# A change to a kernel

A Trainium2 kernel in Tile for eight cores. Each change is traced through the code before it is run; then its result is given, and at the end why.

## The inputs

From the reference program:

~~~python
D_MODEL = 4096
BATCH = 1
SEQ = 256
DEPTH = 1
POOL_WINDOWS = (2, 4, 8, 16)
POOL_GROUPS = 4
POOL_WIDTH = D_MODEL // 2
POOL_GROUP_DIM = POOL_WIDTH // POOL_GROUPS
HEAD_DIM = 128
N_Q_HEADS = D_MODEL // 256
N_KV_HEADS = N_Q_HEADS // 4
GQA_GROUP = N_Q_HEADS // N_KV_HEADS
NSA_WIDTH = N_Q_HEADS * HEAD_DIM
KV_WIDTH = N_KV_HEADS * HEAD_DIM
N_NSA_BRANCHES = 3
CMP_BLOCK = 32
CMP_STRIDE = 16
SLC_BLOCK = 64
SLC_TOPK = 16
WINDOW = 512
Q_BLOCK = 128
N_MERGE = 2
IN_WIDTHS = (POOL_WIDTH, POOL_WIDTH, NSA_WIDTH, NSA_WIDTH, KV_WIDTH, KV_WIDTH, KV_WIDTH, KV_WIDTH, KV_WIDTH, KV_WIDTH, N_NSA_BRANCHES * N_Q_HEADS, N_MERGE * D_MODEL)
IN_WIDTH = 2 * POOL_WIDTH + 2 * NSA_WIDTH + 6 * KV_WIDTH + N_NSA_BRANCHES * N_Q_HEADS + N_MERGE * D_MODEL
EPS = 1e-6
NEG_INF = -1e30
FORCED_SCORE = 1e6
kernel_name = 'hybrid_pool_nsa_gated_trunk'
_drawn_inputs = setup_float32
def setup_float32(seed: int = 0) -> dict:
    key = jax.random.key(0)
    ks = jax.random.split(key, 16)
    def nrm(k, shape, s):
        return jax.random.normal(k, shape, jnp.float32) * s
    return {
        'x': nrm(ks[0], (BATCH, SEQ, D_MODEL), 1.0),
        'norm_g': 1.0 + nrm(ks[1], (DEPTH, D_MODEL), 0.02),
        'w_in': nrm(ks[2], (DEPTH, D_MODEL, IN_WIDTH), D_MODEL ** -0.5),
        'merge_bias': nrm(ks[3], (DEPTH, N_MERGE, D_MODEL), 0.01),
        'pool_w': nrm(ks[4], (DEPTH, POOL_GROUPS, POOL_GROUP_DIM, POOL_GROUP_DIM), POOL_GROUP_DIM ** -0.5),
        'pool_scale': 1.0 + nrm(ks[5], (DEPTH, POOL_WIDTH), 0.1),
        'q_norm_g': 1.0 + nrm(ks[6], (DEPTH, HEAD_DIM), 0.02),
        'k_norm_g': 1.0 + nrm(ks[7], (DEPTH, N_NSA_BRANCHES, HEAD_DIM), 0.02),
        'cmp_pe': nrm(ks[8], (DEPTH, 2, CMP_BLOCK, HEAD_DIM), 0.1),
        'cmp_w1': nrm(ks[9], (DEPTH, 2, CMP_BLOCK * HEAD_DIM, HEAD_DIM), (CMP_BLOCK * HEAD_DIM) ** -0.5),
        'cmp_b1': nrm(ks[10], (DEPTH, 2, HEAD_DIM), 0.01),
        'cmp_w2': nrm(ks[11], (DEPTH, 2, HEAD_DIM, HEAD_DIM), HEAD_DIM ** -0.5),
        'w_pool_up': nrm(ks[12], (DEPTH, POOL_WIDTH, D_MODEL), POOL_WIDTH ** -0.5),
        'w_nsa_up': nrm(ks[13], (DEPTH, NSA_WIDTH, D_MODEL), NSA_WIDTH ** -0.5),
        'w_out': nrm(ks[14], (DEPTH, D_MODEL, D_MODEL), D_MODEL ** -0.5),
    }
def setup_float32(seed=0):
    import zlib
    import numpy as np
    out = dict(_drawn_inputs(seed))
    spreads = {}
    factors = {'norm_g': 6.14,
     'merge_bias': 36.201,
     'q_norm_g': 8.0,
     'k_norm_g': 8.0,
     'cmp_pe': 6.917,
     'cmp_b1': 27.772}
    for name, (base, spread) in spreads.items():
        noise = np.random.default_rng([zlib.crc32(name.encode()), seed]).standard_normal(out[name].shape)
        drawn = base * np.exp(spread * noise) if base else spread * noise
        out[name] = jnp.asarray(drawn.astype(out[name].dtype))
    for name, factor in factors.items():
        out[name] = (out[name] * factor).astype(out[name].dtype)
    return out
def setup_inputs():
    return {k: jnp.asarray(v).astype(jnp.bfloat16) for k, v in setup_float32(0).items()}
~~~

## The kernel

This version passes the check below. Parts that the changes do not touch are left out, as marked.

~~~python
from contextlib import ExitStack
import ml_dtypes
import numpy as np
from concourse import bass, mybir
F32 = mybir.dt.float32
F16 = mybir.dt.float16
ENG = mybir.EngineType
BF = mybir.dt.bfloat16
ALU = mybir.AluOpType
ACTF = mybir.ActivationFunctionType
AX = mybir.AxisListType
EPS = 1e-6
NEG = -1e30
T = 256
KT = 32
C_PU, C_PZ, C_Q, C_NZ, C_KV, C_G, C_M = 0, 2048, 4096, 6144, 8192, 11264, 11312
FA, FP = 3, 5
POOLF0 = 4 * FA * 128
def input_shard_spec():
    return {}
def const_tables():
    p = np.arange(128)[:, None]
    f = np.zeros((4, 128, 4 + 2 + 512 + 32 + 128 + 5), np.float32)
    for h in range(4):
        for j in range(4):
            f[h, :, j] = 2.0 ** (-8.0 * (4 * h + j + 1) / 16)
    f[:, :, 4] = (np.arange(128) >= 31)[None]
    f[:, :, 5] = 1.0
    for t in range(2):
        tok = t * 128 + p
        key = np.arange(256)[None]
        f[:, :, 6 + t * 256:6 + (t + 1) * 256] = np.where(key <= tok, key - tok, NEG)
        end = np.arange(15)[None] * 16 + 31
        f[:, :, 518 + t * 16:518 + t * 16 + 15] = np.where(end <= tok, end - tok, NEG)
    f[:, :, 550:678] = np.eye(128)
    for h in range(4):
        for i in range(5):
            f[h, :, 678 + i] = 1.0 if (h * 5 + i) // 4 in (1, 3) else 0.0
    ident = np.eye(128).astype(ml_dtypes.bfloat16)
    a = np.zeros((4, 128, 2, 256), np.float64)
    for g, w in enumerate((2, 4, 8, 16)):
        for t in range(256):
            lo = max(t + 1 - w, 0)
            for s in range(lo, t + 1):
                a[g, s % 128, s // 128, t] += 1.0 / (t + 1 - lo)
            a[g, t % 128, t // 128, t] -= 1.0
    return f, ident, a.reshape(4, 128, 512).astype(ml_dtypes.bfloat16)
def kernel(tc, ins, outs):
# ... lines 49 to 55 left out
    cf, cid, ca = const_tables()
    cf_d = nc.inline_tensor(cf, name="cf")
    cid_d = nc.inline_tensor(cid, name="cid")
    ca_d = nc.inline_tensor(ca, name="ca")
    with ExitStack() as es:
        P = es.enter_context(tc.sbuf_pool(name="main", bufs=1))
        xgT = P.tile([128, KT, T], BF, name="xgT")
        every = P.tile([128, 8, 4, T], BF, name="every")
        mine = P.tile([128, 4, T], BF, name="mine")
        yk = P.tile([128, 2 * 8 * FP * 128], BF, name="yk")
        yall = [yk[:, i * 5120:(i + 1) * 5120].rearrange("p (s a f) -> p s a f", s=8, a=FP) for i in range(2)]
        kvall = yk[:].bitcast(F16).rearrange("p (s u f) -> p s u f", s=8, u=5)
        kvunit = yk[:].bitcast(F16).rearrange("p (u f) -> p u f", u=40)
        late = xgT[:].rearrange("p a b -> p (a b)")
        ymine = [late[:, i * 640:(i + 1) * 640].rearrange("p (a b) -> p a b", a=FP) for i in range(2)]
        pg = late[:, 1280:2560].bitcast(F32).rearrange("p (a b) -> p a b", a=FP)
        xres = late[:, 2560:3584].rearrange("p (a b) -> p a b", a=2)
        osz = [(0, 0, 512), (1, 0, 256), (1, 256, 256)]
        oall = [v.rearrange("p (r f) -> p r f", r=8) for v in
                (late[:, 4096:8192], every[:].rearrange("p s a f -> p (s a f)")[:, 0:2048], every[:].rearrange("p s a f -> p (s a f)")[:, 2048:4096])]
        omine = [mine[:].rearrange("p a f -> p (a f)")[:, o:o + n] for o, n in ((0, 512), (512, 256), (768, 256))]
        kcall = P.tile([128, 8, 16], F16, name="kcall")
        kcmine = P.tile([128, 16], F16, name="kcmine")
        gvec = P.tile([32, 128], BF, name="gvec")
        gT = P.tile([128, 32], F32, name="gT")
        vecs = P.tile([128, 128], BF, name="vecs")
        vT = P.tile([128, 128], F32, name="vT")
        ident = P.tile([128, 128], BF, name="ident")
        identf = P.tile([128, 128], F32, name="identf")
        ss = P.tile([128, 2, 8], F32, name="ss")
        rstd = P.tile([128, 2], F32, name="rstd")
        rstd_bc = P.tile([128, T], F32, name="rstd_bc")
        mh = P.tile([128, 2, FP], F32, name="mh")
        th = P.tile([128, 2, FP, T], F16, name="th")
        mhalf = P.tile([128, 16], F32, name="mhalf")
        nc.vector.memset(mhalf[:], -0.5)
        nc.vector.memset(kcmine[:], 0.0)
        warm = P.tile([128, 512], BF, name="warm")
        nc.vector.memset(warm[:], 0.0)
        ones = P.tile([128, 1], BF, name="ones")
        nc.vector.memset(ones[:], 1.0)
        W = es.enter_context(tc.sbuf_pool(name="w", bufs=10))
        xc = []
        for i in range(2):
            xw = W.tile([128, 4096], BF, name="wt", tag="wt")
            xc += [xw[:, j * 1024:(j + 1) * 1024].rearrange("p (t c) -> p t c", t=2) for j in range(4)]
        def xload(c):
            nc.sync.dma_start(out=xc[c], in_=x[:, c * 512:(c + 1) * 512].rearrange("(t p) c -> p t c", p=128))
        nc.scalar.dma_start(out=gvec[:], in_=ins["norm_g"][0, :].rearrange("(k p) -> k p", p=128))
        nc.scalar.dma_start(out=ident[:], in_=cid_d[:, :])
        xload(0)
        xload(1)
        with tc.psum_pool(name="warmp", bufs=1) as WP:
            wps = WP.tile([128, 512], F32, name="wps")
            for i in range(9):
                nc.tensor.matmul(wps[:], lhsT=warm[:, 0:128], rhs=warm[:], start=True, stop=True)
        pid = nc.partition_id()
        h = pid // 2
        with tc.collective(replica_groups=[list(range(8))], sems=10,
                           shared_outs=[every[:], kcall[:], yk[:], xgT[:]]) as cc:
            s_kc, s_gp, s_kv = cc.sems[0:3]
            s_y = cc.sems[3:5]
            s_o = cc.sems[5:8]
            s_gn = cc.sems[8:10]
            def program(attn):
                nf = FA if attn else FP
                f0 = h * (FA * 128) if attn else h * (FP * 128) + POOLF0
                with ExitStack() as st:
                    S = st.enter_context(tc.sbuf_pool(name="arm", bufs=1))
                    TMP = st.enter_context(tc.sbuf_pool(name="tmp", bufs=2))
                    nmm = 4 if attn else 6
                    MM = st.enter_context(tc.psum_pool(name="mm", bufs=nmm))
                    MS = st.enter_context(tc.psum_pool(name="ms", bufs=8 - nmm))
                    st.enter_context(tc.manual_schedule(engines={ENG.PE, ENG.Activation, ENG.DVE, ENG.SP, ENG.Pool}))
                    def bank():
                        return MM.tile([128, 512], F32, name="mm", tag="mm")
                    def misc(dt=F32):
                        return MS.tile([128, 512 if dt == F32 else 1024], dt, name="ms", tag="ms")
                    gated = []
                    def wtile():
                        t = W.tile([128, 4096], BF, name="wt", tag="wt")
                        if gated:
                            gated[0] -= 1
                            if gated[0] < 0:
                                gated.clear()
                                nc.gpsimd.memset(t[:, 0:1], 0.0)
                        return t
                    def chunks(n, ncol):
                        m = 4096 // ncol
                        return [(k, min(m, n - k)) for k in range(0, n, m)]
                    def rows(src, r0, nk, c0, ncol):
                        return src[r0:r0 + nk * 128, bass.ds(c0, ncol)].rearrange("(k p) c -> p k c", p=128)
                    def wload(src, r0, c0, ncol, nk):
                        v = wtile()[:, :nk * ncol].rearrange("p (k c) -> p k c", k=nk)
                        nc.sync.dma_start(out=v, in_=rows(src, r0, nk, c0, ncol))
                        return v
                    def fill(gen, n):
                        for _ in range(n):
                            if next(gen, None) is None:
                                return
                    def drain(gen):
                        for _ in gen:
                            pass
# ... lines 159 to 171 left out
                    nc.gpsimd.dma_start(out=identf[:], in_=cf_d[0, :, 550:678])
                    if attn:
                        cst = S.tile([128, 683], F32, name="cst")
                        nc.gpsimd.dma_start(out=cst[:], in_=cf_d[bass.ds(h, 1), :, :].rearrange("o p c -> p (o c)"))
                    else:
                        am = S.tile([128, 2, 256], BF, name="am")
# ... lines 178 to 189 left out
                    def xtrans(c):
                        ps = misc(BF)
                        for k in range(4):
                            for t in range(2):
                                nc.tensor.transpose(ps[:, k * 256 + t * 128:k * 256 + t * 128 + 128], xc[c][:, t, k * 128:(k + 1) * 128], ident[:])
                        for k in range(4):
                            kt = c * 4 + k
                            if k % 2 == 0:
                                nc.vector.tensor_scalar(out=xgT[:, kt, :], in0=ps[:, k * 256:(k + 1) * 256], scalar1=gT[:, kt:kt + 1], scalar2=None, op0=ALU.mult)
                            else:
                                nc.scalar.activation(xgT[:, kt, :], ps[:, k * 256:(k + 1) * 256], ACTF.Copy, scale=gT[:, kt:kt + 1])
                    def xsq(c):
                        junk = TMP.tile([128, 1024], BF, name="junk", tag="ptb")
                        nc.scalar.activation(junk[:, 0:512], xc[c][:, 0, :], ACTF.Square, accum_out=ss[:, 0, c:c + 1])
                        junk2 = TMP.tile([128, 2, T], F32, name="junk2", tag="sb1")[:].rearrange("p a b -> p (a b)")
                        nc.vector.tensor_tensor_reduce(out=junk2, in0=xc[c][:, 1, :], in1=xc[c][:, 1, :], scale=1.0, scalar=0.0, op0=ALU.mult, op1=ALU.add, accum_out=ss[:, 1, c:c + 1])
                    def mm_t(acc, wk, kt, nb):
                        for i in range(nb):
                            nc.tensor.matmul(acc[i // 2][:, (i % 2) * 256:(i % 2) * 256 + 256], lhsT=wk[:, i * 128:(i + 1) * 128], rhs=xgT[:, kt, :],
                                             start=(kt == 0 and i % 2 == 0), stop=(kt == 31), skip_group_check=True)
                    def mm_tok(acc, wk, kt, ncol):
                        for t in range(2):
                            nc.tensor.matmul(acc[t][:, 0:ncol], lhsT=xgT[:, kt, t * 128:(t + 1) * 128], rhs=wk[:, 0:ncol], start=(kt == 0), stop=(kt == 31))
                    def half_of(acc, i):
                        return acc[i // 2][:, (i % 2) * 256:(i % 2) * 256 + 256]
                    acc = [misc(), misc()] if attn else [bank(), bank()]
                    xtrans(0)
                    xsq(0)
                    for c in range(8):
# ... lines 219 to 226 left out
                        for k in range(4):
                            kt = c * 4 + k
                            (mm_t if attn else mm_tok)(acc, wc[c // 2][:, kt % 8, :], kt, 4 if attn else 512)
                    def group_t(src, src_c, ncol, post, parts=None):
                        nb = ncol // 128
                        acc = [bank() for _ in range((nb + 1) // 2)]
# ... lines 233 to 244 left out
                    sz = S.tile([128, 4, T], F32, name="sz")
                    def post_z(i, ps):
                        zs = TMP.tile([128, T], F32, name="zs", tag="zs")
                        nc.vector.tensor_tensor(zs[:], ps, rstd_bc[:], op=ALU.mult)
                        tz = TMP.tile([128, T], F32, name="tz", tag="tz")
                        nc.scalar.activation(tz[:], zs[:], ACTF.Tanh, scale=0.5)
                        nc.vector.scalar_tensor_tensor(out=sz[:, i, :], in0=tz[:], scalar=1.0, in1=zs[:], op0=ALU.add, op1=ALU.mult)
                    rb = S.tile([128, 2, 128], F32, name="rb")
                    def rstd_calc():
                        s2 = S.tile([128, 2], F32, name="s2")
                        nc.vector.tensor_reduce(out=s2[:], in_=ss[:], axis=AX.X, op=ALU.add)
                        nc.vector.tensor_scalar(out=s2[:], in0=s2[:], scalar1=1.0 / 4096, scalar2=EPS, op0=ALU.mult, op1=ALU.add)
                        nc.gpsimd.tensor_tensor(rstd[:], s2[:], mhalf[:, 0:2], op=ALU.pow)
                        for t in range(2):
                            nc.vector.tensor_copy(rb[:, t, :], rstd[:, t:t + 1].broadcast_to([128, 128]))
                    def rstd_spread():
                        psr = misc()
                        for t in range(2):
                            nc.tensor.matmul(psr[:, t * 128:(t + 1) * 128], lhsT=rb[:, t, :], rhs=identf[:], start=True, stop=True)
                        nc.vector.tensor_copy(rstd_bc[:], psr[:, 0:256])
                    def mgroups():
                        for m in range(2):
                            def post_m(i, ps, m=m):
                                ms = TMP.tile([128, T], F32, name="ms_", tag="zs")
                                nc.vector.tensor_tensor(ms[:], ps, rstd_bc[:], op=ALU.mult)
                                nc.scalar.activation(th[:, m, i, :], ms[:], ACTF.Tanh, scale=0.5, bias=mh[:, m, i:i + 1])
                            yield from group_t(w_in, C_M + m * 4096 + f0, nf * 128, post_m)
                    def hidden(ckv):
                        Mt = S.tile([128, 32, 16], BF, name="Mt")
                        cv = ckv[:].rearrange("p (n l) -> p l n", l=16)
                        for hf in range(2):
                            nc.vector.tensor_tensor(Mt[:, hf * 16:(hf + 1) * 16, 0:15], cv[:, :, hf:hf + 15],
                                                    vT[:, V_PE + hf * 16:V_PE + hf * 16 + 16].rearrange("p (l o) -> p l o", o=1).broadcast_to([128, 16, 15]), op=ALU.add)
                        return Mt
                    def hidden_mm(Mt, w1):
                        psh = misc()
                        for l in range(32):
                            nc.tensor.matmul(psh[:, 0:15], lhsT=w1[:, l, :], rhs=Mt[:, l, 0:15], start=(l == 0), stop=(l == 31))
                        hs = S.tile([128, 16], F32, name="hs")
                        nc.vector.tensor_scalar(out=hs[:, 0:15], in0=psh[:, 0:15], scalar1=vT[:, V_B1 + ci:V_B1 + ci + 1], scalar2=None, op0=ALU.add)
                        ht = S.tile([128, 16], F32, name="ht")
                        nc.scalar.activation(ht[:, 0:15], hs[:, 0:15], ACTF.Tanh, scale=0.5)
                        nc.vector.tensor_scalar(out=ht[:, 0:15], in0=ht[:, 0:15], scalar1=0.5, scalar2=0.5, op0=ALU.mult, op1=ALU.add)
                        hid = S.tile([128, 16], BF, name="hid")
                        nc.vector.tensor_tensor(hid[:, 0:15], ht[:, 0:15], hs[:, 0:15], op=ALU.mult)
                        return hid
                    def w12():
                        w1 = wtile()[:].rearrange("p (l c) -> p l c", l=32)
                        nc.sync.dma_start(out=w1, in_=ins["cmp_w1"][0, ci].rearrange("(l p) c -> p l c", p=128))
                        w2 = S.tile([128, 128], BF, name="w2")
                        nc.sync.dma_start(out=w2[:], in_=ins["cmp_w2"][0, ci])
                        return w1, w2
                    kg = S.tile([128, 3], F32, name="kg")
                    if attn:
                        qh = S.tile([128, 4, T], BF, name="qh")
                        ql = S.tile([128, 4, T], BF, name="ql")
                        kv = S.tile([128, 5, T], F16, name="kv")
                        sq = kv[:, 0:4, :].bitcast(BF)
                        akv = [[bank(), bank()], [misc(), misc()]]
                        gt = S.tile([128, 2, 4, 3], F32, name="gt")
                        kvmine = S.tile([128, 5, 2, 128], F16, name="kvmine")
                        rstd_calc()
                        gw = S.tile([128, KT, 12], BF, name="gw")
                        nc.sync.dma_start(out=gw[:], in_=rows(w_in, 0, KT, h * 12 + C_G, 12))
                        wkv = []
                        for k0, nk in chunks(32, 652):
# ... lines 311 to 313 left out
                            wkv += [wv[:, k, :] for k in range(nk)]
                        def kvgroup():
                            for kt in range(KT):
                                for t in range(2):
                                    for i, (c0, n) in enumerate(((0, 384), (384, 268))):
                                        nc.tensor.matmul(akv[i][t][:, 0:n], lhsT=xgT[:, kt, t * 128:(t + 1) * 128], rhs=wkv[kt][:, c0:c0 + n], start=(kt == 0), stop=(kt == 31))
                                yield 1
                        def kvp(u, t):
                            return akv[0][t][:, u * 128:(u + 1) * 128] if u < 3 else akv[1][t][:, (u - 3) * 128:(u - 2) * 128]
                        for j in range(4):
                            a = half_of(acc, j)
                            nc.scalar.activation(sq[:, j, :], a, ACTF.Square)
                            nc.vector.tensor_copy(qh[:, j, :], a)
                            nc.vector.tensor_tensor(ql[:, j, :], a, qh[:, j, :], op=ALU.subtract)
                        kvg = kvgroup()
                        fill(kvg, 12)
                        rstd_spread()
                        nc.vector.tensor_scalar(out=kg[:], in0=vT[:, V_KG:V_KG + 3], scalar1=vT[:, V_QG:V_QG + 1], scalar2=None, op0=ALU.mult)
                        r2 = S.tile([128, 2], F32, name="r2")
                        nc.vector.tensor_tensor(r2[:], rstd[:], rstd[:], op=ALU.mult)
                        rh = S.tile([128, 2], F32, name="rh")
# ... lines 335 to 339 left out
                        cn = S.tile([128, 4, 2], F32, name="cn")
                        cq = S.tile([128, 4, 2], F32, name="cq")
                        def rms_coef(dst, ssq, tmp, n, mul):
                            nc.vector.tensor_tensor(tmp, ssq, r2[:].rearrange("p (o b) -> p o b", o=1).broadcast_to([128, n, 2]), op=ALU.mult)
                            nc.vector.tensor_scalar(out=tmp, in0=tmp, scalar1=1.0 / 128, scalar2=EPS, op0=ALU.mult, op1=ALU.add)
                            nc.gpsimd.tensor_tensor(dst, tmp, mhalf[:, 0:n * 2].rearrange("p (a b) -> p a b", b=2), op=ALU.pow)
                        rms_coef(cq[:], psn[:, 0:8].rearrange("p (a b) -> p a b", b=2), cn[:], 4, None)
                        nc.vector.tensor_tensor(cq[:], cq[:], rstd[:].rearrange("p (o b) -> p o b", o=1).broadcast_to([128, 4, 2]), op=ALU.mult)
                        nc.vector.tensor_scalar(out=cq[:], in0=cq[:], scalar1=128.0 ** -0.5, scalar2=None, op0=ALU.mult)
                        bias = S.tile([128, 4, 512], F32, name="bias")
                        bc = S.tile([128, 4, 32], F32, name="bc")
# ... lines 351 to 354 left out
                        ksq = S.tile([128, 5, 2], F32, name="ksq")
                        for t in range(2):
                            for i, n in ((0, 3), (1, 2)):
                                ksb = TMP.tile([128, 2, T], F32, name="ksb", tag="sb1")[:].rearrange("p a b -> p (a b)")[:, 0:n * 128]
# ... lines 359 to 363 left out
                        kn = S.tile([128, 5, 2], F32, name="kn")
                        ck = S.tile([128, 5, 2], F32, name="ck")
                        rms_coef(ck[:], ksq[:], kn[:], 5, None)
                        nc.vector.tensor_scalar(out=ck[:], in0=ck[:], scalar1=-1.0, scalar2=None, op0=ALU.add)
                        nc.vector.tensor_tensor(ck[:], ck[:], cst[:, 678:683].rearrange("p (a o) -> p a o", o=1).broadcast_to([128, 5, 2]), op=ALU.mult)
# ... lines 369 to 378 left out
                        w1, w2 = w12()
                        cc.wait_inc(s_kv, 8, acquire=[kvall])
                        cc.wait_inc(s_kc, 8, acquire=[kcall[:]])
                        kcT = S.tile([128, 1, 16], F16, name="kcT")
                        nc.vector.tensor_copy(kcT[:], kcall[:, bass.ds(h * 2 + 1, 1), :])
# ... lines 384 to 390 left out
                        identh = S.tile([128, 128], F16, name="identh")
                        nc.vector.tensor_copy(identh[:], ident[:])
                        def qk(ps, j, t, rhs):
                            nc.tensor.matmul(ps, lhsT=qh[:, j, t * 128:(t + 1) * 128], rhs=rhs, start=True, stop=False)
                            nc.tensor.matmul(ps, lhsT=ql[:, j, t * 128:(t + 1) * 128], rhs=rhs, start=False, stop=True)
# ... lines 396 to 404 left out
                        kT = S.tile([128, 2, T], F16, name="kT")
                        for i in range(2):
                            nc.vector.tensor_scalar(out=kT[:, i, :], in0=pkt[:, i * 256:(i + 1) * 256], scalar1=kg[:, 1 + i:2 + i], scalar2=None, op0=ALU.mult)
                        cvv = S.tile([128, T], BF, name="cvv")
                        nc.scalar.copy(cvv[:], pkt[:, 512:768])
                        sc = S.tile([128, 4, 2, 16], F32, name="sc")
# ... lines 411 to 415 left out
                        mc = S.tile([128, 8], F32, name="mc")
# ... lines 417 to 421 left out
                        def stA(j):
                            for t in range(2):
                                K = 128 * (t + 1)
                                ps = misc()
                                v = ps[:, 0:2 * K].rearrange("p (b k) -> p b k", b=2)
                                for b in range(2):
                                    qk(v[:, b, :], j, t, kT[:, b, 0:K])
                                sbs[j, t] = v
                        def stB1(j):
                            for t in range(2):
                                K = 128 * (t + 1)
                                sb = TMP.tile([128, 2, K], F32, name="sb", tag=f"sb{t}")
                                nc.vector.scalar_tensor_tensor(out=sb[:], in0=sbs[j, t], scalar=cq[:, j, t:t + 1],
                                                               in1=bias[:, j:j + 1, t * 256:t * 256 + K].broadcast_to([128, 2, K]), op0=ALU.mult, op1=ALU.add)
                                nm = TMP.tile([128, 2], F32, name="nm", tag=f"nm{t}")
                                nc.vector.tensor_reduce(out=nm[:], in_=sb[:], axis=AX.X, op=ALU.max, negate=True)
                                sums = TMP.tile([128, 2], F32, name="sums", tag=f"sums{t}")
                                for b in range(2):
                                    nc.scalar.activation(sb[:, b, :], sb[:, b, :], ACTF.Exp, bias=nm[:, b:b + 1], accum_out=sums[:, b:b + 1])
                                sbs[j, t] = (sb, sums)
                        def stB2(j):
                            for t in range(2):
                                K = 128 * (t + 1)
                                sb, sums = sbs[j, t]
                                nc.vector.reciprocal(sums[:], sums[:])
                                nc.vector.tensor_tensor(sums[:], sums[:], gt[:, t, j, 1:3], op=ALU.mult)
                                pb = TMP.tile([128, 2, K], BF, name="pb", tag=f"pb{t}")
                                for b in range(2):
                                    nc.vector.tensor_scalar(out=pb[:, b, :], in0=sb[:, b, :], scalar1=sums[:, b:b + 1], scalar2=None, op0=ALU.mult)
                                sbs[j, t] = pb
                        def stC(j):
                            pt = misc(BF)
                            for t in range(2):
                                pb = sbs[j, t]
                                for b in range(2):
                                    for kb_ in range(t + 1):
                                        o = b * 384 + (t * 128 if kb_ == 0 else 256)
                                        nc.tensor.transpose(pt[:, o:o + 128], pb[:, b, kb_ * 128:(kb_ + 1) * 128], ident[:])
                                nc.tensor.transpose(pt[0:15, 768 + t * 128:768 + (t + 1) * 128], pcb[:, j * 2 + t, 0:15], ident[:])
                            ptb = TMP.tile([128, 1024], BF, name="ptb", tag="ptb")
                            nc.scalar.copy(ptb[:, 0:768], pt[:, 0:768])
                            nc.scalar.copy(ptb[0:15, 768:1024], pt[0:15, 768:1024])
                            sbs[j] = ptb
                        def stD(j):
                            ptb = sbs[j]
                            po = misc()
                            nc.tensor.matmul(po[:, 0:256], lhsT=vc[0:15, :], rhs=ptb[0:15, 768:1024], start=True, stop=False)
                            for b in range(2):
                                nc.tensor.matmul(po[:, 0:256], lhsT=kv[:, 2 + 2 * b, 0:128], rhs=ptb[:, b * 384:b * 384 + 256], start=False, stop=False)
                                nc.tensor.matmul(po[:, 128:256], lhsT=kv[:, 2 + 2 * b, 128:256], rhs=ptb[:, b * 384 + 256:b * 384 + 384], start=False, stop=(b == 1))
                            nc.vector.scalar_tensor_tensor(out=mine[:, j, :], in0=po[:, 0:256], scalar=0.5, in1=sz[:, j, :], op0=ALU.mult, op1=ALU.mult)
# ... lines 473 to 477 left out
                        sm = S.tile([128, 8], F32, name="sm")
# ... lines 479 to 483 left out
                        pcb = S.tile([128, 8, 16], BF, name="pcb")
# ... lines 485 to 489 left out
                        for j in range(4):
                            stC(j)
                            if j == 0:
                                psc = misc()
                                nc.tensor.matmul(psc[0:15, 0:128], lhsT=hid[:, 0:15], rhs=w2[:], start=True, stop=True)
                                vc = S.tile([16, 128], BF, name="vc")
# ... lines 496 to 506 left out
                    else:
                        u = S.tile([128, 2, 512], BF, name="u")
# ... lines 509 to 513 left out
                        sch = S.tile([128, 4], F32, name="sch")
# ... lines 515 to 518 left out
                        ckk = S.tile([128, T], BF, name="ckk")
                        def post_k(i, ps):
                            nc.vector.tensor_tensor(ckk[:], ps, rstd_bc[:], op=ALU.mult)
                        drain(group_t(w_in, None, 128, post_k, parts=(h * 128 + C_KV,)))
# ... lines 523 to 530 left out
                        kcf = S.tile([16, 128], F32, name="kcf")
                        ks2 = S.tile([16, 2], F32, name="ks2")
# ... lines 533 to 535 left out
                        kcb = S.tile([16, 128], F32, name="kcb")
# ... lines 537 to 543 left out
                        pw = S.tile([128, 4, 512], BF, name="pw")
                        nc.sync.dma_start(out=pw[:], in_=ins["pool_w"][0, bass.ds(h, 1), :, :].rearrange("o (k p) c -> p (o k) c", p=128))
                        mT = S.tile([128, 4, T], BF, name="mT")
# ... lines 547 to 552 left out
                        fill(mg, 16)
                        cc.wait_inc(s_kv, 8, acquire=[kvall])
                        nc.gpsimd.tensor_copy(mine[:, 3, 0:4], kvall[:, 0::2, 0, 0])
                        for ob in range(4):
# ... lines 557 to 560 left out
                        cc.remote_dma_broadcast_einops(every[:], mine[:], remote_sem=s_gp, repeat="R p a f -> S p R a f")
                        cc.wait_inc(s_kc, 8, acquire=[kcall[:]])
                        drain(mg)
                    upw = []
# ... lines 565 to 569 left out
                    nc.sync.dma_start(out=xres, in_=x[:, bass.ds(pid * 512, 512)].rearrange("(t p) c -> p t c", p=128))
                    cc.wait_inc(s_gp, 8, acquire=[every[:, 1::2]])
                    for i in range(2):
                        cc.wait_inc(s_gn[i], 8, acquire=[every[:, 0::2, 2 * i:2 * i + 2]])
                    for half in range(2):
                        hs_ = slice(half * 128, half * 128 + 128)
                        bk = [bank() for _ in range(nf)]
                        for b in range(nf):
                            for kt in range(16):
                                nc.tensor.matmul(bk[b][:, 0:128], lhsT=upw[kt][:, b * 128:(b + 1) * 128], rhs=every[:, 2 * (kt // 4) + 1, kt % 4, hs_], start=(kt == 0), stop=(kt == 15))
                            nc.vector.scalar_tensor_tensor(out=pg[:, b, :], in0=th[:, 0, b, hs_], scalar=1.0, in1=bk[b][:, 0:128], op0=ALU.add, op1=ALU.mult)
                        for b in range(nf):
                            for kt in range(16):
                                nc.tensor.matmul(bk[b][:, 128:256], lhsT=upw[16 + kt][:, b * 128:(b + 1) * 128], rhs=every[:, 2 * (kt // 4), kt % 4, hs_], start=(kt == 0), stop=(kt == 15))
                            yt = TMP.tile([128, 128], F32, name="yt", tag="yt")
                            nc.vector.scalar_tensor_tensor(out=yt[:], in0=th[:, 1, b, hs_], scalar=1.0, in1=bk[b][:, 128:256], op0=ALU.add, op1=ALU.mult)
                            nc.vector.tensor_tensor(ymine[half][:, b, :], yt[:], pg[:, b, :], op=ALU.add)
                        cc.remote_dma_broadcast_einops(yall[half][:, :, 0:nf, :], ymine[half][:, 0:nf, :], remote_sem=s_y[half], repeat="R p a f -> S p R a f")
                        cc.wait_inc(s_y[half], 16, acquire=[yall[half]])
                    for oi, (half, c0, ncol) in enumerate(osz):
                        ps = bank()
                        for kt in range(32):
                            if kt < 4 * FA:
                                slot, b = 2 * (kt // FA), kt % FA
                            else:
                                slot, b = 2 * ((kt - 4 * FA) // FP) + 1, (kt - 4 * FA) % FP
                            nc.tensor.matmul(ps[:, 0:ncol], lhsT=yall[half][:, slot, b, :], rhs=wout[kt // 8][:, kt % 8, c0:c0 + ncol], start=(kt == 0), stop=(kt == 31))
                        nc.vector.scalar_tensor_tensor(out=omine[oi], in0=ps[:, 0:ncol], scalar=0.5, in1=xres[:, half, c0:c0 + ncol], op0=ALU.mult, op1=ALU.add)
                        cc.remote_dma_broadcast_einops(oall[oi], omine[oi], remote_sem=s_o[oi], repeat="R p f -> S p R f")
                        cc.wait_inc(s_o[oi], 16, acquire=[oall[oi]])
            with tc.If(pid % 2 == 0) as cmp:
                program(True)
            with cmp.Else():
                program(False)
        for oi, (half, c0, ncol) in enumerate(osz):
            nc.sync.dma_start(out=out[half * 128:half * 128 + 128, :].rearrange("p (r f) -> p r f", r=8)[:, :, c0:c0 + ncol], in_=oall[oi])
~~~

## The check

Each version is built for the chip and then run in the instruction-level simulator with its race detector on. The run must end, and the outputs must be finite and agree with the reference within bounds. A version can fail by a data race, a semaphore race, a deadlock, NaN or inf, wrong values, a read of memory that it has not written, or a refusal by the build. The simulator fills memory that was never written with NaN and refuses most reads of bytes that still belong to an earlier tile. Tile gives a tile its slot at its first write; tiles of one tag take their slots in the order in which the code first writes them, while other ready work may be reordered; a deadlock over slots is found when the kernel is built. The race detector takes semaphore waits and drains, with what follows from them, as order. Queue order serves between TensorE's matmuls and transposes, except in the row-tile case below; on another engine it does not order a compute instruction's write after an earlier compute instruction's read, whatever the distance. It also counts as data races, when nothing orders them, two engines on one PSUM bank and 32-partition quadrant, reads included; two matmuls from different row tiles of one tiling mode into one bank and quadrant; and two Pool instructions in which different Q7 cores both read or both write the same 16 partitions, the cores being counted from each operand's start partition. A wait on an engine's compute instruction covers its earlier compute instructions. Most reads of SBUF or PSUM bytes last written under another tensor's name are refused, padding included.

## Change 1, to the kernel above

~~~diff
--- before.py
+++ after.py
@@ -2,6 +2,7 @@
 import ml_dtypes
 import numpy as np
 from concourse import bass, mybir
+from concourse.masks import make_identity
 F32 = mybir.dt.float32
 F16 = mybir.dt.float16
 ENG = mybir.EngineType
@@ -20,7 +21,7 @@
     return {}
 def const_tables():
     p = np.arange(128)[:, None]
-    f = np.zeros((4, 128, 4 + 2 + 512 + 32 + 128 + 5), np.float32)
+    f = np.zeros((4, 128, 4 + 2 + 512 + 32 + 5), np.float32)
     for h in range(4):
         for j in range(4):
             f[h, :, j] = 2.0 ** (-8.0 * (4 * h + j + 1) / 16)
@@ -32,11 +33,9 @@
         f[:, :, 6 + t * 256:6 + (t + 1) * 256] = np.where(key <= tok, key - tok, NEG)
         end = np.arange(15)[None] * 16 + 31
         f[:, :, 518 + t * 16:518 + t * 16 + 15] = np.where(end <= tok, end - tok, NEG)
-    f[:, :, 550:678] = np.eye(128)
     for h in range(4):
         for i in range(5):
-            f[h, :, 678 + i] = 1.0 if (h * 5 + i) // 4 in (1, 3) else 0.0
-    ident = np.eye(128).astype(ml_dtypes.bfloat16)
+            f[h, :, 550 + i] = 1.0 if (h * 5 + i) // 4 in (1, 3) else 0.0
     a = np.zeros((4, 128, 2, 256), np.float64)
     for g, w in enumerate((2, 4, 8, 16)):
         for t in range(256):
@@ -44,7 +43,7 @@
             for s in range(lo, t + 1):
                 a[g, s % 128, s // 128, t] += 1.0 / (t + 1 - lo)
             a[g, t % 128, t // 128, t] -= 1.0
-    return f, ident, a.reshape(4, 128, 512).astype(ml_dtypes.bfloat16)
+    return f, a.reshape(4, 128, 512).astype(ml_dtypes.bfloat16)
 def kernel(tc, ins, outs):
     nc = tc.nc
     x = ins["x"][0]
@@ -53,9 +52,8 @@
     w_nu = ins["w_nsa_up"][0]
     w_o = ins["w_out"][0]
     out = outs[0][0]
-    cf, cid, ca = const_tables()
+    cf, ca = const_tables()
     cf_d = nc.inline_tensor(cf, name="cf")
-    cid_d = nc.inline_tensor(cid, name="cid")
     ca_d = nc.inline_tensor(ca, name="ca")
     with ExitStack() as es:
         P = es.enter_context(tc.sbuf_pool(name="main", bufs=1))
@@ -68,12 +66,12 @@
         kvunit = yk[:].bitcast(F16).rearrange("p (u f) -> p u f", u=40)
         late = xgT[:].rearrange("p a b -> p (a b)")
         ymine = [late[:, i * 640:(i + 1) * 640].rearrange("p (a b) -> p a b", a=FP) for i in range(2)]
-        pg = late[:, 1280:2560].bitcast(F32).rearrange("p (a b) -> p a b", a=FP)
-        xres = late[:, 2560:3584].rearrange("p (a b) -> p a b", a=2)
-        osz = [(0, 0, 512), (1, 0, 256), (1, 256, 256)]
+        pg = late[:, 1280:3840].bitcast(F32).rearrange("p (a b) -> p a b", a=FP)
+        xres = P.tile([128, 2, 512], BF, name="xres")
+        osz = [(0, 0, 512), (1, 0, 384), (1, 384, 128)]
         oall = [v.rearrange("p (r f) -> p r f", r=8) for v in
-                (late[:, 4096:8192], every[:].rearrange("p s a f -> p (s a f)")[:, 0:2048], every[:].rearrange("p s a f -> p (s a f)")[:, 2048:4096])]
-        omine = [mine[:].rearrange("p a f -> p (a f)")[:, o:o + n] for o, n in ((0, 512), (512, 256), (768, 256))]
+                (late[:, 4096:8192], every[:].rearrange("p s a f -> p (s a f)")[:, 0:3072], every[:].rearrange("p s a f -> p (s a f)")[:, 3072:4096])]
+        omine = [mine[:].rearrange("p a f -> p (a f)")[:, o:o + n] for o, n in ((0, 512), (512, 384), (896, 128))]
         kcall = P.tile([128, 8, 16], F16, name="kcall")
         kcmine = P.tile([128, 16], F16, name="kcmine")
         gvec = P.tile([32, 128], BF, name="gvec")
@@ -82,6 +80,8 @@
         vT = P.tile([128, 128], F32, name="vT")
         ident = P.tile([128, 128], BF, name="ident")
         identf = P.tile([128, 128], F32, name="identf")
+        identh = P.tile([128, 128], F16, name="identh")
+        warmf = P.tile([128, 1], F32, name="warmf")
         ss = P.tile([128, 2, 8], F32, name="ss")
         rstd = P.tile([128, 2], F32, name="rstd")
         rstd_bc = P.tile([128, T], F32, name="rstd_bc")
@@ -102,21 +102,24 @@
         def xload(c):
             nc.sync.dma_start(out=xc[c], in_=x[:, c * 512:(c + 1) * 512].rearrange("(t p) c -> p t c", p=128))
         nc.scalar.dma_start(out=gvec[:], in_=ins["norm_g"][0, :].rearrange("(k p) -> k p", p=128))
-        nc.scalar.dma_start(out=ident[:], in_=cid_d[:, :])
+        make_identity(nc, ident[:])
+        nc.vector.tensor_copy(identf[:], ident[:])
+        nc.vector.tensor_copy(identh[:], ident[:])
+        nc.scalar.activation(warmf[:], warm[:, 0:1], ACTF.Exp)
         xload(0)
         xload(1)
         with tc.psum_pool(name="warmp", bufs=1) as WP:
             wps = WP.tile([128, 512], F32, name="wps")
-            for i in range(9):
+            for i in range(11):
                 nc.tensor.matmul(wps[:], lhsT=warm[:, 0:128], rhs=warm[:], start=True, stop=True)
         pid = nc.partition_id()
         h = pid // 2
-        with tc.collective(replica_groups=[list(range(8))], sems=10,
+        with tc.collective(replica_groups=[list(range(8))], sems=12,
                            shared_outs=[every[:], kcall[:], yk[:], xgT[:]]) as cc:
             s_kc, s_gp, s_kv = cc.sems[0:3]
-            s_y = cc.sems[3:5]
-            s_o = cc.sems[5:8]
-            s_gn = cc.sems[8:10]
+            s_o = cc.sems[3:6]
+            s_gn = cc.sems[6:8]
+            s_y = [cc.sems[8:10], cc.sems[10:12]]
             def program(attn):
                 nf = FA if attn else FP
                 f0 = h * (FA * 128) if attn else h * (FP * 128) + POOLF0
@@ -169,9 +172,8 @@
                         nc.gpsimd.dma_start(out=vecs[r:r + n, :], in_=src)
                         r += n
                     nv = r
-                    nc.gpsimd.dma_start(out=identf[:], in_=cf_d[0, :, 550:678])
                     if attn:
-                        cst = S.tile([128, 683], F32, name="cst")
+                        cst = S.tile([128, 555], F32, name="cst")
                         nc.gpsimd.dma_start(out=cst[:], in_=cf_d[bass.ds(h, 1), :, :].rearrange("o p c -> p (o c)"))
                     else:
                         am = S.tile([128, 2, 256], BF, name="am")
@@ -215,6 +217,9 @@
                     acc = [misc(), misc()] if attn else [bank(), bank()]
                     xtrans(0)
                     xsq(0)
+                    psw = misc()
+                    for i in range(2):
+                        nc.tensor.matmul(psw[:], lhsT=warm[:, 0:128], rhs=warm[:], start=True, stop=True)
                     for c in range(8):
                         if c < 7:
                             xtrans(c + 1)
@@ -296,14 +301,12 @@
                         return w1, w2
                     kg = S.tile([128, 3], F32, name="kg")
                     if attn:
-                        qh = S.tile([128, 4, T], BF, name="qh")
-                        ql = S.tile([128, 4, T], BF, name="ql")
+                        qh = S.tile([128, 4, T], F16, name="qh")
                         kv = S.tile([128, 5, T], F16, name="kv")
                         sq = kv[:, 0:4, :].bitcast(BF)
                         akv = [[bank(), bank()], [misc(), misc()]]
                         gt = S.tile([128, 2, 4, 3], F32, name="gt")
                         kvmine = S.tile([128, 5, 2, 128], F16, name="kvmine")
-                        rstd_calc()
                         gw = S.tile([128, KT, 12], BF, name="gw")
                         nc.sync.dma_start(out=gw[:], in_=rows(w_in, 0, KT, h * 12 + C_G, 12))
                         wkv = []
@@ -320,14 +323,14 @@
                                 yield 1
                         def kvp(u, t):
                             return akv[0][t][:, u * 128:(u + 1) * 128] if u < 3 else akv[1][t][:, (u - 3) * 128:(u - 2) * 128]
+                        rstd_calc()
+                        kvg = kvgroup()
+                        fill(kvg, 4)
+                        rstd_spread()
                         for j in range(4):
-                            a = half_of(acc, j)
-                            nc.scalar.activation(sq[:, j, :], a, ACTF.Square)
-                            nc.vector.tensor_copy(qh[:, j, :], a)
-                            nc.vector.tensor_tensor(ql[:, j, :], a, qh[:, j, :], op=ALU.subtract)
-                        kvg = kvgroup()
-                        fill(kvg, 12)
-                        rstd_spread()
+                            nc.vector.tensor_tensor(qh[:, j, :], half_of(acc, j), rstd_bc[:], op=ALU.mult)
+                            nc.scalar.activation(sq[:, j, :], qh[:, j, :], ACTF.Square)
+                        fill(kvg, 8)
                         nc.vector.tensor_scalar(out=kg[:], in0=vT[:, V_KG:V_KG + 3], scalar1=vT[:, V_QG:V_QG + 1], scalar2=None, op0=ALU.mult)
                         r2 = S.tile([128, 2], F32, name="r2")
                         nc.vector.tensor_tensor(r2[:], rstd[:], rstd[:], op=ALU.mult)
@@ -343,8 +346,8 @@
                             nc.vector.tensor_tensor(tmp, ssq, r2[:].rearrange("p (o b) -> p o b", o=1).broadcast_to([128, n, 2]), op=ALU.mult)
                             nc.vector.tensor_scalar(out=tmp, in0=tmp, scalar1=1.0 / 128, scalar2=EPS, op0=ALU.mult, op1=ALU.add)
                             nc.gpsimd.tensor_tensor(dst, tmp, mhalf[:, 0:n * 2].rearrange("p (a b) -> p a b", b=2), op=ALU.pow)
-                        rms_coef(cq[:], psn[:, 0:8].rearrange("p (a b) -> p a b", b=2), cn[:], 4, None)
-                        nc.vector.tensor_tensor(cq[:], cq[:], rstd[:].rearrange("p (o b) -> p o b", o=1).broadcast_to([128, 4, 2]), op=ALU.mult)
+                        nc.vector.tensor_scalar(out=cn[:], in0=psn[:, 0:8].rearrange("p (a b) -> p a b", b=2), scalar1=1.0 / 128, scalar2=EPS, op0=ALU.mult, op1=ALU.add)
+                        nc.gpsimd.tensor_tensor(cq[:], cn[:], mhalf[:, 0:8].rearrange("p (a b) -> p a b", b=2), op=ALU.pow)
                         nc.vector.tensor_scalar(out=cq[:], in0=cq[:], scalar1=128.0 ** -0.5, scalar2=None, op0=ALU.mult)
                         bias = S.tile([128, 4, 512], F32, name="bias")
                         bc = S.tile([128, 4, 32], F32, name="bc")
@@ -365,7 +368,7 @@
                         ck = S.tile([128, 5, 2], F32, name="ck")
                         rms_coef(ck[:], ksq[:], kn[:], 5, None)
                         nc.vector.tensor_scalar(out=ck[:], in0=ck[:], scalar1=-1.0, scalar2=None, op0=ALU.add)
-                        nc.vector.tensor_tensor(ck[:], ck[:], cst[:, 678:683].rearrange("p (a o) -> p a o", o=1).broadcast_to([128, 5, 2]), op=ALU.mult)
+                        nc.vector.tensor_tensor(ck[:], ck[:], cst[:, 550:555].rearrange("p (a o) -> p a o", o=1).broadcast_to([128, 5, 2]), op=ALU.mult)
                         for t in range(2):
                             nc.vector.tensor_scalar(out=ck[:, :, t], in0=ck[:, :, t], scalar1=1.0, scalar2=rstd[:, t:t + 1], op0=ALU.add, op1=ALU.mult)
                         for u in range(5):
@@ -388,11 +391,8 @@
                                 nc.vector.tensor_copy(kv[:, p, :], src)
                             else:
                                 nc.scalar.copy(kv[:, p, :], src)
-                        identh = S.tile([128, 128], F16, name="identh")
-                        nc.vector.tensor_copy(identh[:], ident[:])
                         def qk(ps, j, t, rhs):
-                            nc.tensor.matmul(ps, lhsT=qh[:, j, t * 128:(t + 1) * 128], rhs=rhs, start=True, stop=False)
-                            nc.tensor.matmul(ps, lhsT=ql[:, j, t * 128:(t + 1) * 128], rhs=rhs, start=False, stop=True)
+                            nc.tensor.matmul(ps, lhsT=qh[:, j, t * 128:(t + 1) * 128], rhs=rhs, start=True, stop=True)
                         psS = misc()
                         for j in range(4):
                             for t in range(2):
@@ -447,7 +447,7 @@
                                 nc.vector.tensor_tensor(sums[:], sums[:], gt[:, t, j, 1:3], op=ALU.mult)
                                 pb = TMP.tile([128, 2, K], BF, name="pb", tag=f"pb{t}")
                                 for b in range(2):
-                                    nc.vector.tensor_scalar(out=pb[:, b, :], in0=sb[:, b, :], scalar1=sums[:, b:b + 1], scalar2=None, op0=ALU.mult)
+                                    (nc.vector if t == 0 else nc.gpsimd).tensor_scalar(out=pb[:, b, :], in0=sb[:, b, :], scalar1=sums[:, b:b + 1], scalar2=None, op0=ALU.mult)
                                 sbs[j, t] = pb
                         def stC(j):
                             pt = misc(BF)
@@ -567,36 +567,42 @@
                             v = wload(src, k0 * 128, f0, nf * 128, nk)
                             upw += [v[:, k, :] for k in range(nk)]
                     wout = [wload(w_o, kc * 1024, pid * 512, 512, 8) for kc in range(4)]
-                    nc.sync.dma_start(out=xres, in_=x[:, bass.ds(pid * 512, 512)].rearrange("(t p) c -> p t c", p=128))
+                    nc.sync.dma_start(out=xres[:], in_=x[:, bass.ds(pid * 512, 512)].rearrange("(t p) c -> p t c", p=128))
                     cc.wait_inc(s_gp, 8, acquire=[every[:, 1::2]])
                     for i in range(2):
                         cc.wait_inc(s_gn[i], 8, acquire=[every[:, 0::2, 2 * i:2 * i + 2]])
+                    bk = [bank() for _ in range(nf)]
+                    for b in range(nf):
+                        for kt in range(16):
+                            nc.tensor.matmul(bk[b][:, 0:256], lhsT=upw[kt][:, b * 128:(b + 1) * 128], rhs=every[:, 2 * (kt // 4) + 1, kt % 4, :], start=(kt == 0), stop=(kt == 15))
+                        nc.vector.scalar_tensor_tensor(out=pg[:, b, :], in0=th[:, 0, b, :], scalar=1.0, in1=bk[b][:, 0:256], op0=ALU.add, op1=ALU.mult)
+                    nsa_kt = [s * 4 + p * 2 + i for p in range(2) for s in range(4) for i in range(2)]
+                    ysp = ((0, 2), (2, 3)) if attn else ((0, 3), (3, 5))
                     for half in range(2):
                         hs_ = slice(half * 128, half * 128 + 128)
-                        bk = [bank() for _ in range(nf)]
+                        o = 256 + half * 128
                         for b in range(nf):
-                            for kt in range(16):
-                                nc.tensor.matmul(bk[b][:, 0:128], lhsT=upw[kt][:, b * 128:(b + 1) * 128], rhs=every[:, 2 * (kt // 4) + 1, kt % 4, hs_], start=(kt == 0), stop=(kt == 15))
-                            nc.vector.scalar_tensor_tensor(out=pg[:, b, :], in0=th[:, 0, b, hs_], scalar=1.0, in1=bk[b][:, 0:128], op0=ALU.add, op1=ALU.mult)
-                        for b in range(nf):
-                            for kt in range(16):
-                                nc.tensor.matmul(bk[b][:, 128:256], lhsT=upw[16 + kt][:, b * 128:(b + 1) * 128], rhs=every[:, 2 * (kt // 4), kt % 4, hs_], start=(kt == 0), stop=(kt == 15))
+                            for n, kt in enumerate(nsa_kt):
+                                nc.tensor.matmul(bk[b][:, o:o + 128], lhsT=upw[16 + kt][:, b * 128:(b + 1) * 128], rhs=every[:, 2 * (kt // 4), kt % 4, hs_], start=(n == 0), stop=(n == 15))
                             yt = TMP.tile([128, 128], F32, name="yt", tag="yt")
-                            nc.vector.scalar_tensor_tensor(out=yt[:], in0=th[:, 1, b, hs_], scalar=1.0, in1=bk[b][:, 128:256], op0=ALU.add, op1=ALU.mult)
-                            nc.vector.tensor_tensor(ymine[half][:, b, :], yt[:], pg[:, b, :], op=ALU.add)
-                        cc.remote_dma_broadcast_einops(yall[half][:, :, 0:nf, :], ymine[half][:, 0:nf, :], remote_sem=s_y[half], repeat="R p a f -> S p R a f")
-                        cc.wait_inc(s_y[half], 16, acquire=[yall[half]])
+                            nc.vector.scalar_tensor_tensor(out=yt[:], in0=th[:, 1, b, hs_], scalar=1.0, in1=bk[b][:, o:o + 128], op0=ALU.add, op1=ALU.mult)
+                            nc.vector.tensor_tensor(ymine[half][:, b, :], yt[:], pg[:, b, hs_], op=ALU.add)
+                            for i, (b0, b1) in enumerate(ysp):
+                                if b + 1 == b1:
+                                    cc.remote_dma_broadcast_einops(yall[half][:, :, b0:b1, :], ymine[half][:, b0:b1, :], remote_sem=s_y[half][i], repeat="R p a f -> S p R a f")
+                        for i in range(2):
+                            ra, rp = ((0, 2), (0, 3)) if i == 0 else ((2, 3), (3, 5))
+                            cc.wait_inc(s_y[half][i], 16, acquire=[yall[half][:, 0::2, ra[0]:ra[1]], yall[half][:, 1::2, rp[0]:rp[1]]])
+                    order = [(s, b) for s in range(8) for b in (range(2) if s % 2 == 0 else range(3))] + [(s, b) for s in range(8) for b in ((2,) if s % 2 == 0 else (3, 4))]
                     for oi, (half, c0, ncol) in enumerate(osz):
                         ps = bank()
-                        for kt in range(32):
-                            if kt < 4 * FA:
-                                slot, b = 2 * (kt // FA), kt % FA
-                            else:
-                                slot, b = 2 * ((kt - 4 * FA) // FP) + 1, (kt - 4 * FA) % FP
-                            nc.tensor.matmul(ps[:, 0:ncol], lhsT=yall[half][:, slot, b, :], rhs=wout[kt // 8][:, kt % 8, c0:c0 + ncol], start=(kt == 0), stop=(kt == 31))
+                        for n, (slot, b) in enumerate(order):
+                            kt = (slot // 2) * FA + b if slot % 2 == 0 else 4 * FA + (slot // 2) * FP + b
+                            nc.tensor.matmul(ps[:, 0:ncol], lhsT=yall[half][:, slot, b, :], rhs=wout[kt // 8][:, kt % 8, c0:c0 + ncol], start=(n == 0), stop=(n == 31))
                         nc.vector.scalar_tensor_tensor(out=omine[oi], in0=ps[:, 0:ncol], scalar=0.5, in1=xres[:, half, c0:c0 + ncol], op0=ALU.mult, op1=ALU.add)
                         cc.remote_dma_broadcast_einops(oall[oi], omine[oi], remote_sem=s_o[oi], repeat="R p f -> S p R f")
                         cc.wait_inc(s_o[oi], 16, acquire=[oall[oi]])
+                    nc.gpsimd.tensor_copy(oall[0][:, 0, 0:1], oall[0][:, 0, 0:1])
             with tc.If(pid % 2 == 0) as cmp:
                 program(True)
             with cmp.Else():
~~~

### Trace

1. Hunks in order.
- `make_identity` is imported; `const_tables` loses eye columns 550:678 and `ident`, and the branch mask moves to 550:555. `cst` becomes [128, 555].
- `pg` becomes `late[:, 1280:3840]`; `xres` gets its own tile; `osz`, `oall`, `omine` go from 512/256/256 to 512/384/128.
- `identh` and `warmf` join the main pool. `ident` is built on chip and copied to `identf` and `identh`; an Exp runs on `warm`.
- 11 warm matmuls replace 9. `sems=12`; `s_o`, `s_gn`, `s_y` are renumbered.
- The DMA into `identf` goes. `psw = misc()` with two matmuls is added after `xsq(0)`, tag "ms".
- `qh` becomes F16 and `ql` goes. `rstd_calc`, `kvgroup` and `rstd_spread` move ahead of the reads of `acc`.
- `cq` loses a factor of rstd. `qk` becomes one matmul. Half of the `pb` work moves to Pool.
- The tail: `bk` holds 256 pool columns plus two NSA halves; y is sent in two parts per half; the output matmuls are reordered; one Pool copy on `oall[0]` is added.

2. Constant table. Width: 4+2+512+32+5 = 555. The mask writes `f[h, :, 550 + i]` for i = 0..4, and the reader takes `cst[:, 550:555]`. Bias columns end at 549. The indices agree.

3. Identities. `make_identity(nc, ident[:])` writes `ident`; the two `nc.vector.tensor_copy` calls write `identf` and `identh` whole, under those names, before any arm begins. `warmf` reads `warm`, which a memset filled. Every one of these bytes is written first. The helper's body is not printed.

4. Layout of `late`. `ymine` covers 0..1280. `pg` holds 5*256 F32 = 2560 BF elements, 1280..3840. `oall[0]` starts at 4096, so nothing overlaps. `oall[1]` is 8*384 = 3072 elements of `every`, `oall[2]` is 8*128 = 1024, ending at 4096. `omine` ends at 896+128 = 1024 = 4*256. Shapes fit.

5. Semaphores. 0:3, 3:6, 6:8, 8:10 and 10:12 make 12 disjoint ones. `s_y[half][i]` gets one broadcast per core for each i: attn sends (0,2) at b = 1 and (2,3) at b = 2; pool sends (0,3) at b = 2 and (3,5) at b = 4. Each wait names 16, as the former `s_y` wait did for one broadcast per core. The acquire regions match what the two kinds of sender write. The counts agree.

6. `psw` and the "ms" slots during the x phase. In the attn arm `nmm = 4`, so MS has `bufs=8 - nmm` = 4 slots, one bank each. A tile takes a slot at its first write. First writes run: `psv`, xtrans(0), psw, then inside the c loop xtrans(1) and, from `mm_t`, `acc[0]` and `acc[1]`. The fifth and the sixth need a slot back. The xtrans(0) tile is read only by its DVE and ACT copies, which come earlier, and `psw` has no reader, so slots return. From then on `acc` holds two slots and xtrans and, at c == 6, `psv` use the other two. In the pool arm there are two MS slots and `acc` comes from `bank()`, so xtrans, `psw` and `psv` share them. This addition waits on nothing later than itself.

7. The moved block in the attn arm. Who holds "ms" slots when `rstd_spread()` runs?
- After the c loop, `acc[0]` and `acc[1]` hold two slots. Their values are q: four heads, two per bank through `half_of(acc, j)`.
- `akv = [[bank(), bank()], [misc(), misc()]]` names two more "ms" tiles. They take slots at first write.
- `fill(kvg, 4)` runs kt = 0..3. At kt = 0, t = 0, i = 1, a matmul writes `akv[1][0][:, 0:268]`; at t = 1 one writes `akv[1][1]`. The third and fourth slots are now taken.
- `rstd_spread()` then does `psr = misc()` and writes `psr[:, 0:128]` by a matmul. It is a fifth live "ms" tile with four slots.

8. Can any of the four come free before that write?
- `akv[1]` is still accumulating: only kt 0..3 of 32 are done, and `kvp(u, t)` for u = 3, 4 reads it after the group ends. Not free.
- `acc` was formerly read before the group: `nc.vector.tensor_copy(qh[:, j, :], a)`, the `ql` subtract and the Square all stood ahead of `fill(kvg, 12)`. Those reads are removed. The new reader is `nc.vector.tensor_tensor(qh[:, j, :], half_of(acc, j), rstd_bc[:], op=ALU.mult)`, after `rstd_spread()`.
- That reader needs `rstd_bc`, which is written by `nc.vector.tensor_copy(rstd_bc[:], psr[:, 0:256])`, which needs `psr`, which needs a slot.
- A release of `acc` depends on all its accessors, the qh multiply among them.

The cycle is `psr` -> slot of `acc` -> qh multiply -> `rstd_bc` -> `psr`. It closes without any timing assumption.

9. Could an unseen line break it? Lines 219 to 226 lie in the c loop, before the last `mm_t` into `acc`, and lines 311 to 313 concern the kv weights. `group_t` has its own local `acc`. The printed qh line reads `acc` after `psr` regardless of those lines. The pool widths are printed: `bufs=8 - nmm` with `nmm = 4 if attn else 6`. Could reordering help? The engines are under `manual_schedule`, and even with free order "ms" tiles are first written in code order, so `akv[1]` precedes `psr`; and `akv[1]` cannot finish and release first, because first its consumers need further "ms" work after `psr`. In the old order, `acc` was read out before `psr` asked, so a slot came back; that release is what the move removed.

10. The remaining places. `qh` as F16 multiplies F16 `kT` and `kcT`; `cq` takes its norm from squares of already scaled q, so dropping the rstd factor is consistent. `pb` on Pool has SBUF operands only, which is legal for an engine without PSUM access.

11. Tail banks. `bk[b]` puts the pool sum in 0:256 and the halves at 256 and 384. The `start` at n = 0 clears bits over the whole bank but not data (the Trainium skill, PSUM page), and each earlier group there is finished, so sums survive. DVE reads of `bk[b]` against later PE writes to the same tile are same-tile dependencies. Attn needs three `bk` of four slots, pool five of six.

12. Output order. For attn slots kt = (slot//2)*3 + b; for pool slots kt = 12 + (slot//2)*5 + b. `order` has 8+12 entries, then 4+8: 32, each kt once. The `nsa_kt` list covers 0..15 once.

13. Weighing. Only one fault appears: five live tiles on four "ms" slots in the attn arm, with the fifth needed by the reader that would release one of the others. It is certain on every schedule and would be met while slots are assigned, before any value is computed. The forecast is a deadlock found at build.

Verdict before the run: it deadlocks (chance of passing: 4 in 100).

### Result

The version deadlocked.

~~~text
concourse.bass_interp.DeadlockException: Deadlock detected!
Tile wt_805 (needed by I-806, InstDMACopy from kernel.py::153) is waiting for a slot of tag 'wt' (without tag= or offset=, a tile's tag is its name) of pool 'w' (bufs=10); all of that tag's slots are held by wt_127, wt_128, wt_506, wt_509, wt_512, wt_515, wt_518, wt_521, wt_737, wt_771.
Tile ms_546 (needed by I-547, InstMatmult from kernel.py::268) is waiting for a slot of tag 'ms' (without tag= or offset=, a tile's tag is its name) of pool 'ms' (bufs=4); all of that tag's slots are held by ms_220, ms_221, ms_500, ms_501.
If the tiles on a line above must be live at the same time, raise bufs= for their tag or give some of them another tag.
Core 0, ins I-548, InstMatmult from kernel.py::268 deadlocked waiting for instruction I-547, InstMatmult from kernel.py::268 to start in instruction I-548
Core 0, ins I-549, InstTensorCopy from kernel.py::269 deadlocked waiting for instruction I-547, InstMatmult from kernel.py::268 to complete in instruction I-549
Core 0, ins I-549, InstTensorCopy from kernel.py::269 deadlocked waiting for instruction I-548, InstMatmult from kernel.py::268 to complete in instruction I-549
Core 0, ins I-550, InstTensorTensor from kernel.py::331 deadlocked waiting for instruction I-549, InstTensorCopy from kernel.py::269 to complete in instruction I-550
Core 0, ins I-551, InstActivation from kernel.py::332 deadlocked waiting for instruction I-550, InstTensorTensor from kernel.py::331 to complete in instruction I-551
Core 0, ins I-552, InstTensorTensor from kernel.py::331 deadlocked waiting for instruction I-549, InstTensorCopy from kernel.py::269 to complete in instruction I-552
Core 0, ins I-552, InstTensorTensor from kernel.py::331 deadlocked waiting for instruction I-550, InstTensorTensor from kernel.py::331 to start in instruction I-552
[cut]
~~~

## Trying a fix

Steps 7 and 8 of the trace found this fault. `ms_546` is `psr`; `ms_220`, `ms_221` are `acc` and `ms_500`, `ms_501` are `akv[1]`. The `wt_805` line likely follows from that stall. A repair owes attn's `psr` a slot outside "ms"; only `akv[0]` then holds "mm".

~~~diff
--- before.py
+++ after.py
@@ -264,5 +264,5 @@
                             nc.vector.tensor_copy(rb[:, t, :], rstd[:, t:t + 1].broadcast_to([128, 128]))
                     def rstd_spread():
-                        psr = misc()
+                        psr = bank() if attn else misc()
                         for t in range(2):
                             nc.tensor.matmul(psr[:, t * 128:(t + 1) * 128], lhsT=rb[:, t, :], rhs=identf[:], start=True, stop=True)
~~~

In the attn arm "mm" has four slots and `akv[0]` holds two, so `psr` gets a third and frees it after the copy into `rstd_bc`. The qh multiplies then release `acc` before `psn` asks. PSUM stays at eight banks, and the pool arm is unchanged. The remaining risk is a second fault that the build stop hid: the split y sends, the F16 `qh`, or the Pool work on `pb`. The trace found none there, so a pass is likelier than not. Chance of passing: 77 in 100.

The patched version passed the check.

The run confirms that the "ms" fault is gone and that no second one was hidden; the patched version was not run on a chip. The patch cures the fault, keeps the whole change and only borrows an "mm" slot for `psr`. That only `akv[0]` holds "mm" and that `psn` asks later for "ms" rest partly on left-out lines. The try says that a repair owes attn's `psr` a slot outside "ms"; that is too strict. Calling `rstd_spread()` before `fill(kvg, 4)` is another place to mend: `psr` then asks while `akv[1]` does not yet hold its two "ms" slots. That variant was not run.

## Why change 1 failed

The deciding rule: a tile waits at its first write until a slot of its tag is free, and a tile is released only after its last access. In the kernel before the change the Square, copy and subtract read `acc` without `rstd_bc`, and stood before the group, so two slots came back before `psr` asked.

On a chip. The build stops while the instructions are being ordered, so no program exists and nothing reaches a chip.

The trace in hindsight. The forecast was right, by the real cause: the deciding steps 7 and 8 hold. One item of step 1 is wrong: `rstd_calc` did not move ahead of the reads of `acc`. It already stood before them, and the change moves it later, though still before them. Only the `kvgroup`, `fill(kvg, 4)` and `rstd_spread` calls move ahead.

One clause in step 9 is a guess: "its consumers need further "ms" work after `psr`". Some of those consumers are in left-out lines; the printed reason is simpler, that the other 28 `kt` steps of `kvgroup` are issued after `psr`.

Step 3 left `make_identity` unseen. The patched version differs from the failing one only in the `psr` line, so its run settles the doubts about the identities, semaphores, tail banks and `order` for this check. The added Pool copy on `oall[0]` was listed in step 1 and not traced; the patched version contains it too.

To carry over. When a change delays the reads of PSUM tiles behind a value made through another tile, count the tiles of that tag live at the new tile's first write. If they hold all its slots, check that at least one of them can be released without that value and without work ordered after the new tile.
